# A change to a kernel

A Trainium2 kernel in raw Bass. Each change is traced through the code before it is run; then its result is given, and at the end why.

## The inputs

From the reference program:

~~~python
D_MODEL = 1024
BATCH = 1
SEQ = 512
DEPTH = 4
N_MIXERS = 3
N_MLA_LAYERS = (DEPTH + 2) // 3
N_SWA_LAYERS = (DEPTH + 1) // 3
N_FOX_LAYERS = DEPTH // 3
BLOCK = 128
NEG_INF = -1e30
RMS_EPS = 1e-6
LN_EPS = 1e-5
DEEPNORM_ALPHA = (2 * DEPTH) ** 0.25
DEEPNORM_BETA = (8 * DEPTH) ** -0.25
MLA_HEADS = 16
MLA_NOPE_DIM = 64
MLA_ROPE_DIM = 32
MLA_V_DIM = 64
MLA_Q_RANK = 384
MLA_KV_RANK = 256
ROPE_THETA = 10000.0
MLA_WIDTH = MLA_HEADS * MLA_V_DIM
MLA_IN = MLA_Q_RANK + MLA_KV_RANK + MLA_ROPE_DIM + MLA_WIDTH
SWA_Q_HEADS = 16
SWA_KV_HEADS = 4
SWA_GROUP = SWA_Q_HEADS // SWA_KV_HEADS
SWA_HEAD_DIM = 64
WINDOW = 128
SWA_WIDTH = SWA_Q_HEADS * SWA_HEAD_DIM
SWA_KV_WIDTH = SWA_KV_HEADS * SWA_HEAD_DIM
SWA_IN = 2 * SWA_WIDTH + 2 * SWA_KV_WIDTH
FOX_HEADS = 16
FOX_HEAD_DIM = 64
FOX_WIDTH = FOX_HEADS * FOX_HEAD_DIM
FOX_IN = 4 * FOX_WIDTH + FOX_HEADS
DEPTH_2 = 1
HEAD_DIM = 64
MIX_WIDTH = D_MODEL
GROUP_WIDTH = MIX_WIDTH // 4
CONV_WIDTH = 3
IDX_HEADS = 8
def setup_inputs(seed=0):
    out = dict(first_inputs(seed))
    for name, value in second_inputs(seed + 1).items():
        if name != "x":
            out[name + "_2"] = value
    return out
def setup_inputs(seed=0):
    import zlib
    import numpy as np
    out = dict(_drawn_inputs(seed))
    spreads = {}
    factors = {'mla_q_norm': 8.0, 'mla_kv_norm': 8.0, 'swa_sinks': 7.72, 'g_ple_2': 23.548}
    for name, (base, spread) in spreads.items():
        noise = np.random.default_rng([zlib.crc32(name.encode()), seed]).standard_normal(out[name].shape)
        drawn = base * np.exp(spread * noise) if base else spread * noise
        out[name] = jnp.asarray(drawn.astype(out[name].dtype))
    for name, factor in factors.items():
        out[name] = (out[name] * factor).astype(out[name].dtype)
    return out
~~~

## The kernel

This version passes the check below. Parts that the changes do not touch are left out, as marked.

~~~python
from contextlib import ExitStack
import numpy as np
import concourse.bass as bass
from concourse import mybir
F32 = mybir.dt.float32
F32R = mybir.dt.float32r
I32 = mybir.dt.int32
ALU = mybir.AluOpType
ACT = mybir.ActivationFunctionType
P = 128
S = 512
T = S // P
# ... lines 13 to 19 left out
BIG = 1e32
HD = 64
HEADS = 16
GROUP = 4
ROPE = 32
# ... lines 25 to 41 left out
CAUSAL_KEYS = [128, 256, 384, 512]
# ... lines 43 to 54 left out
def plan_units(w):
# ... lines 56 to 61 left out
    def rows(name, src, n, first=0):
        for k in range(first, first + n):
            units.append((name, 1, D, [(0, 0, D, src[k * P:(k + 1) * P, :])], 0))
    def mla(j):
# ... lines 66 to 74 left out
        def rope(g):
# ... lines 76 to 170 left out
def build(nc, w, consts, out):
    units = plan_units(w)
    ctx = ExitStack()
    with ctx:
        def sb(name, shape, dt=F32):
# ... lines 176 to 190 left out
        ident, ident_r = sb("ident", [P, P]), sb("ident_r", [P, P], F32R)
# ... lines 192 to 212 left out
        banks = ctx.enter_context(nc.psum_tensor("banks", [P, 8, S], F32))
        bank = [banks[:, i, :] for i in range(8)]
# ... lines 215 to 273 left out
        ps_done, ps_free = sem("ps_done"), sem("ps_free")
        pnb, pexp, pinv, pnorm = sem("pnb"), sem("pexp"), sem("pinv"), sem("pnorm")
        pt_done, pt_free = sem("pt_done"), sem("pt_free")
# ... lines 277 to 282 left out
        class Count:
            def __init__(self):
# ... lines 285 to 294 left out
                self.pair = self.sch = self.tch = self.spill = self.back = self.inv = 0
                self.early = False
# ... lines 297 to 302 left out
        for u, unit in enumerate(units):
# ... lines 304 to 314 left out
        class Head:
            def __init__(self, q, k, rows, vb, v, keys, scale, bias, dst, gate=None, sink=None, sel=False, packed=0):
                self.q, self.k, self.rows, self.vb, self.v, self.keys, self.scale = q, k, rows, VV[vb], v, keys, scale
                self.bias, self.dst, self.gate, self.sink, self.sel, self.p0 = bias, dst, gate, sink, sel, packed
                self.window = keys is WINDOW_KEYS
                self.at = [sum(keys[:t]) for t in range(T)]
                self.pn = [256, 256, 256, 128] if self.window else [512, 384, 256, 128]
                self.pt = [0, self.pn[0], self.pn[0] + self.pn[1] + 128, self.pn[0] + self.pn[1]]
            def score(self, b, t):
                return SB[b][:, self.at[t]:self.at[t] + self.keys[t]]
            def tiles(self, j):
                return range(j, min(j + 2, T) if self.window else T)
        class Pair:
            def __init__(self, q, k, vb, va, keys, scale, bias, dst, gate=None, sinks=None, rope=None, aug=None, sel=False):
                self.rope, self.aug, self.sel = rope, aug, sel
                self.q, self.k, self.vb, self.va, self.keys, self.scale = q, k, VV[vb], va, keys, scale
                self.bias, self.dst, self.gate, self.sinks = bias, dst, gate, sinks
                self.window = keys is WINDOW_KEYS
# ... lines 333 to 338 stand in the diff
                    for j in js:
                        self.pt[j] = n
# ... lines 341 to 346 stand in the diff
            def tiles(self, j):
                return range(j, min(j + 2, T) if self.window else T)
            def t_width(self, js):
                return sum(self.pn[j] for j in js)
        def causal(h):
            return lambda t: zmask[:, S - CAUSAL_KEYS[t]:S]
        def mla_pairs():
            return [Pair(3 + i % 2, i % 3, i // 2 % 2, [(i % 2 * 2 + x) * HD for x in range(2)], CAUSAL_KEYS, MLA_SCALE,
                         lambda t, x: zmask[:, S - CAUSAL_KEYS[t]:S], (OTh, OTl, MLA_OUT[i]), gate=i,
                         rope=(QKl if i % 2 else QKh)[:, 5 + i // 2 % 2, :]) for i in range(HEADS // 2)]
# ... lines 357 to 364 left out
        def rel_pairs():
            return [Pair(p, 4 + p, 1 - p // 2, [(p % 2 * 2 + x) * HD for x in range(2)], CAUSAL_KEYS, SCALE,
                         lambda t, x, p=p: G[:, (2 * p + x + 4) % 8, S - CAUSAL_KEYS[t]:S],
                         (OTh, OTl, (6, 7, 4, 5)[p]), sel=p >= 2) for p in range(4)]
        SEL = [None, misc[:, 0:256], misc[:, 256:640], misc[:, 640:1152]]
        WORK = SEL
        SEL_R = [None, OTl[:, 4, 0:256], OTh[:, 4, 0:384], OTh[:, 5, :]]
# ... lines 372 to 395 left out
        def _(pe):
# ... lines 397 to 459 left out
            def early_ln(*names):
                def early(turn):
                    open_half(names[0])
                    open_half(names[1])
                    turn(3)
                    open_half(names[2])
# ... lines 466 to 492 left out
            def value_half(parts, half):
                o = begin()
                for t in (2 * half, 2 * half + 1):
                    ts = slice(t * P, (t + 1) * P)
# ... lines 497 to 510 left out
            def attention(heads, between=None):
                a0 = c.head
                def scores(i):
                    hd, a = heads[i], a0 + i
                    r = slice(0, hd.rows)
                    if a in ready:
                        groups_stored(pe, ready[a])
                    if hd.rows == HD + 2 and i % 2 == 0 and i != 2:
                        pe.wait_ge(aug_in[i % 4 // 2], 16 * (4 * (i // GROUP) + (0 if i % 4 else 8)))
                    for t in (0, 2, 1, 3):
                        if t != 2 and a:
                            pe.wait_ge(s_free, 3 * (a - 1) + S_BANK[t] + 1)
                        ts = slice(t * P, (t + 1) * P)
                        ks = slice((t + 1) * P - hd.keys[t], (t + 1) * P)
                        mm = three(bank[S_BANK[t]][:, S_COL[t]:S_COL[t] + hd.keys[t]],
                                   QKh[r, hd.q, ts], QKl[r, hd.q, ts], QKh[r, hd.k, ks], QKl[r, hd.k, ks], True, True)
                        if t:
                            mm.then_inc(s_done, 1)
                def turn(i):
                    hd, a = heads[i], a0 + i
                    pe.wait_ge(p_done, a + 1)
                    for j in (0, 1, 3, 2):
                        if j != 3 and a:
                            pe.wait_ge(t_free, 3 * (a - 1) + j + 1)
                        for t in hd.tiles(j):
                            col = hd.at[t] + j * P - ((t + 1) * P - hd.keys[t])
                            o = (hd.pn[1] if j == 3 else 0) + (t - j) * P
                            mm = nc.tensor.transpose(bank[PT_BANK[j]][:, o:o + P], SB[a % 2][:, col:col + P], ident[:, :])
                        if j != 1:
                            mm.then_inc(t_done, 1)
                def mix(i):
                    hd, a = heads[i], a0 + i
                    o = begin()
                    if a in ready_v:
                        groups_stored(pe, ready_v[a])
                    pe.wait_ge(t_free, 3 * a + 3)
                    for j in range(T):
                        mm = nc.tensor.matmul(o[0:HD, j * P:j * P + hd.pn[j]], hd.vb[:, j, hd.v:hd.v + HD],
                                              PT[:, hd.pt[j]:hd.pt[j] + hd.pn[j]], start=(j == 0), stop=(j == T - 1),
                                              skip_group_check=True)
                    end(mm)
                scores(0)
                for i in range(len(heads)):
                    if i + 1 < len(heads):
                        scores(i + 1)
                    if between:
                        between(i)
                    turn(i)
                    if i:
# ... lines 560 to 566 stand in the diff
                    if not 0 <= i < n_pairs or ch >= len(pairs[i].s_chunks):
                        return
                    pr = pairs[i]
                    if ch == 0 and a0 + i in ready_q:
                        groups_stored(pe, ready_q[a0 + i])
                    if ch == 0 and a0 + i in ready_rope:
# ... lines 573 to 580 stand in the diff
                    for t in pr.s_chunks[ch]:
                        ts, ks, cols = at(t)
# ... lines 583 to 589 stand in the diff
                    if pr.sel:
                        pe.wait_ge(ident_round, 1)
                        pe.wait_ge(sel_done, max(pr.s_chunks[ch]))
                    for t in pr.s_chunks[ch]:
                        ts, ks, cols = at(t)
                        if pr.aug:
# ... lines 596 to 612 stand in the diff
                def turn(i, x, ch):
                    if i < 0 or ch >= len(pairs[i].t_chunks):
                        return
                    pr, a = pairs[i], a0 + i
# ... lines 617 to 622 stand in the diff
                            col = pr.at[t] + j * P - ((t + 1) * P - pr.keys[t])
                            mm = nc.tensor.transpose(bank[4 + c.tch % 2][:, o:o + P], SBP[a % 2][x][:, col:col + P], ident[:, :])
                            o += P
                    mm.then_inc(pt_done, 1)
                    c.tch += 1
                def mix(i):
                    if i < 0:
                        return
                    pr, a = pairs[i], a0 + i
                    o = begin()
                    if a in ready_pv:
                        groups_stored(pe, ready_pv[a])
                    pe.wait_ge(pt_free, t_first[i] + 2 * len(pr.t_chunks))
                    for j in range(T):
                        for x in range(2):
                            mm = nc.tensor.matmul(o[HD * x:HD * x + HD, j * P:j * P + pr.pn[j]],
                                                  pr.vb[:, j, pr.va[x]:pr.va[x] + HD],
                                                  PTP[x][:, pr.pt[j]:pr.pt[j] + pr.pn[j]], start=(j == 0), stop=(j == T - 1),
                                                  skip_group_check=True)
                    end(mm)
                    mixed_at[a] = c.g
                def step(i, n):
# ... lines 645 to 648 left out
                    elif n == 2:
                        scores(i + 2, 0)
# ... lines 651 to 654 left out
                    elif n == 5:
                        scores(i + 2, 1)
                    elif n == 6:
                        turn(i, 1, 1)
                    elif n == 7:
# ... lines 660 to 665 stand in the diff
                        points = [4]
                        def next_step():
                            if len(todo) >= points[0]:
                                step(i, todo.pop(0))
                            points[0] -= 1
                        ahead(0)
                        step(i, todo.pop(0))
                        step(i, todo.pop(0))
                        woven.append(next_step)
                        ahead(1)
                        ahead(2)
                        woven.pop()
                    for n in todo:
                        step(i, n)
                    fill(i, 1)
                    fill(i, 2)
                    scores(i + 2, 2)
                    mix(i)
                    fill(i, 3)
                c.pair += n_pairs
            def half_step(k, t, half, src, part, first, last):
                ah, al = src(k, slice(t * P, (t + 1) * P))
                hs = slice(half * S, (half + 1) * S)
                return three(bank[2 * t + half][:, :], ah, al, part[0][:, 0, hs], part[1][:, 0, hs], first, last)
# ... lines 690 to 698 left out
            def out_ahead(name, src, k, chunk_at=None):
                pe.wait_ge(ps_free, c.sch)
# ... lines 701 to 710 left out
            def out_rows(name, n, src, first=True, last=True, turned=None, turn_at=None, chunk_at=None, early=None):
# ... lines 712 to 715 left out
                for k in range(n - held):
                    ahead = k < len(begun)
# ... lines 718 to 722 left out
                    for t in range(T):
                        if ahead and t < 2:
                            continue
                        if paired and k == 0 and t == 2:
                            pe.wait_ge(pt_free, c.tch)
# ... lines 728 to 758 left out
            def turn_tile(t, src, ready=None):
# ... lines 760 to 764 left out
                for half in range(2):
                    for i in range(4):
                        ch = 4 * half + i
# ... lines 768 to 773 left out
            def mla(j):
# ... lines 775 to 799 left out
                def rope(g):
# ... lines 801 to 809 left out
                def keys(g):
                    kv.append(unit("kv_up"))
                    h, l = kv[-1]
                    for x in range(2):
                        o = begin()
                        for k in range(2):
                            mm = three(o[:, :], h[:, k, x * P:(x + 1) * P], l[:, k, x * P:(x + 1) * P],
                                       OTh[:, 3 + k, :], OTl[:, 3 + k, :], k == 0, k == 1)
                        end(mm)
                    ready_q[c.pair + 2 * g] = c.g
                def vals(g):
                    h, l = kv[-1]
                    for half in range(2):
                        o = begin()
                        for t in (2 * half, 2 * half + 1):
                            ts = slice(t * P, (t + 1) * P)
# ... lines 826 to 899 left out
            def fill(i, pos):
                if pos == 1 and i < 5:
                    pair_tile("q", i + 3)
                elif (pos == 2 and 0 <= i < 7) or (pos == 0 and i == -1):
                    tile("gate")
            pair_attention(swa_pairs(), fill, lambda k: out_ahead("out", of(OTh, OTl), k))
            vf = []
            def value_part(o, t, n):
                ts = slice(t * P, (t + 1) * P)
# ... lines 909 to 973 left out
            def idx_block(n):
                t, h0 = 1 + n // 2, n % 2 * 4
                keys = CAUSAL_KEYS[t]
# ... lines 977 to 983 left out
                for half in range(2):
                    for p, (qp, kp) in enumerate(((QKh, QKh), (QKh, QKl), (QKl, QKh))):
                        for x in range(2):
                            r = slice(HD * x, HD * x + HD)
                            mm = nc.tensor.matmul(bank[2 * half + x][:, 0:keys], qp[r, h0 // 2 + half, qs], kp[r, 4, 0:keys],
# ... lines 989 to 1012 left out
            def fill(i, pos):
                if pos == 0:
                    if i < 1:
                        pair_tile("q", i + 3)
                    elif i == 2:
                        value_half(parts, 1)
                        released()
                        released()
                        ready_pv[c.pair + 2] = c.g
                elif pos == 1:
                    if i < 1:
                        pair_tile("k", i + 3)
                    elif i == 1:
                        parts.extend([unit("v"), unit("v")])
                        value_half(parts, 0)
            def mixed_ahead(k):
                if k == 0:
                    pe.wait_ge(conv_lo, 2)
                out_ahead("out", src, k, chunk_at)
            def src(k, ts):
                return OTh[:, OUT_ORDER[k], ts], OTl[:, OUT_ORDER[k], ts]
# ... lines 1034 to 1040 stand in the diff
                row_step(k, t, of(XTh, XTl), ple[k], k == 0, False)
            def ple_early(turn):
                for k in range(4):
                    ple.append(unit("ple_gate"))
# ... lines 1045 to 1051 left out
            for lo, hi in ((0, KF_A), (KF_A, KF)):
# ... lines 1053 to 1056 left out
                out_rows("down", hi - lo, lambda k, ts: (ff_dst[lo + k][0][:, ff_dst[lo + k][2], ts],
                                                         ff_dst[lo + k][1][:, ff_dst[lo + k][2], ts]),
                         first=lo == 0, last=lo > 0, turned=lambda t: HT[t % 2], turn_at=TURNS["rms"], chunk_at=lambda k: ff_at[lo + k], early=ple_early)
# ... lines 1060 to 1081 left out
            def project(t):
# ... lines 1083 to 1091 left out
                ts = slice(t * P, (t + 1) * P)
# ... lines 1093 to 1112 left out
        def _(sp):
# ... lines 1114 to 1123 left out
            for u in range(NU):
# ... lines 1125 to 1138 left out
                if u == conv0 + 1:
                    sp.wait_ge(rel_dma, 16 * 8)
                    sp.wait_ge(xt_lo, mark["mixed"])
# ... lines 1142 to 1151 left out
        def _(act):
# ... lines 1153 to 1162 left out
            def early():
                split(c.u + LEAD)
                c.early = True
# ... lines 1166 to 1212 left out
            def attention(heads, between=None):
                a0 = c.head
                def exps(i):
                    hd, a = heads[i], a0 + i
                    b = a % 2
                    act.wait_ge(nb_done, a + 1)
                    for t in range(T):
                        sc = hd.score(b, t)
                        ins = nc.scalar.activation(sc, sc, ACT.Exp, bias=nb[:, b, t:t + 1], scale=hd.scale,
                                                   accum_out=rs[:, b, t:t + 1])
                    if hd.sink is not None:
                        ins = nc.scalar.activation(es[:, b, 0:4], nb[:, b, 0:4], ACT.Exp, bias=sink[:, hd.sink:hd.sink + 1])
                    ins.then_inc(exp_done, 1)
                def turned(i):
                    hd, a = heads[i], a0 + i
                    if i:
                        act.wait_ge(grp, c.g + 1)
                    for n, j in enumerate((0, 1, 2)):
                        act.wait_ge(t_done, 3 * a + n + 1)
                        width = hd.pn[j] + (P if j == 1 else 0)
                        nc.scalar.activation(PT[:, hd.pt[j]:hd.pt[j] + width], bank[PT_BANK[j]][:, 0:width], ACT.Copy)\
                            .then_inc(t_free, 1)
                def store(i):
                    hd = heads[i]
                    h, l, ch, r0 = hd.dst
                    o = group()
                    if hd.gate is None:
                        hi(h[r0:r0 + HD, ch, :], o[0:HD, :])
                    else:
                        from_tmp(h[r0:r0 + HD, ch, :], otmp[r0:r0 + HD, :])
                exps(0)
                for i in range(len(heads)):
                    if between:
                        between(i)
                    if i + 1 < len(heads):
                        if not c.early:
                            early()
                        exps(i + 1)
                    turned(i)
                    if i:
# ... lines 1253 to 1259 stand in the diff
                        return
                    pr, a = pairs[i], a0 + i
                    b, n0 = a % 2, 4 * x
                    act.wait_ge(pnb, 2 * a + x + 1)
                    for t in range(T):
                        sc = pr.score(b, x, t)
                        ins = nc.scalar.activation(sc, sc, ACT.Exp, bias=nb[:, b, n0 + t:n0 + t + 1], scale=pr.scale,
                                                   accum_out=rs[:, b, n0 + t:n0 + t + 1])
                    if pr.sinks is not None:
                        ins = nc.scalar.activation(es[:, b, n0:n0 + 4], nb[:, b, n0:n0 + 4], ACT.Exp,
                                                   bias=sink[:, pr.sinks[x]:pr.sinks[x] + 1])
                    ins.then_inc(pexp, 1)
                def norm(i, x):
                    if not 0 <= i < n_pairs or pairs[i].gate is not None:
                        return
                    pr, b = pairs[i], (a0 + i) % 2
                    c.inv += 1
                    act.wait_ge(pinv, c.inv)
                    for t in range(T):
# ... lines 1279 to 1290 stand in the diff
                                                 bank[4 + c.tch % 2][:, 0:width], ACT.Copy).then_inc(pt_free, 1)
                            c.tch += 1
                def store(i):
                    if i < 0:
                        return
                    pr = pairs[i]
                    h, l, ch = pr.dst
                    if pr.gate is None:
                        src = group()[:, :]
                        fill(i, 3)
                        nc.scalar.activation(h[:, ch, :], src, ACT.Copy).then_inc(po_hi, 1)
                    else:
                        c.g += 1
                        at_group[i] = c.g
                        fill(i, 3)
                def gated_high(i):
                    if i not in at_group:
                        return
                    h, l, ch = pairs[i].dst
                    g = at_group[i]
                    act.wait_ge(bank_free[(g - 1) % 2], (g + 1) // 2)
# ... lines 1312 to 1317 stand in the diff
                    fill(i, 0)
                    turned(i)
                    gated_high(i - 1)
                    if i not in exps_first:
                        exps(i + 1, 0)
                    if not c.early and 0 <= i < n_pairs - 1:
                        early()
                    fill(i, 5)
                    if i not in exps_first:
                        exps(i + 1, 1)
                    norm(i + 1, 0)
                    fill(i, 1)
                    norm(i + 1, 1)
# ... lines 1331 to 1333 left out
                    store(i)
                gated_high(n_pairs - 1)
                c.pair += n_pairs
# ... lines 1337 to 1344 left out
            def turned_tile(t, save=False):
                ts = slice(t * P, (t + 1) * P)
                for half in range(2):
                    act.wait_ge(xt_done, c.xt + 1)
                    c.xt += 1
                    nc.scalar.activation(XTh[:, 4 * half:4 * half + 4, ts],
                                         bank[2 * t + half][:, :].rearrange("p (k n) -> p k n", k=4), ACT.Copy)\
# ... lines 1352 to 1439 left out
            def rope_tables(j, n):
                rows = slice(ROPE * n, ROPE * n + ROPE)
                act.dma_start(COS[rows, :], consts["rope"][0:ROPE, :]).then_inc(rope_in[j], 16)
                act.dma_start(SIN[rows, :], consts["rope"][ROPE:2 * ROPE, :]).then_inc(rope_in[j], 16)
            def mla(j):
# ... lines 1445 to 1475 left out
                def rope(g):
# ... lines 1477 to 1481 left out
                def keys(g, x):
                    if x == 0:
                        advance()
                    hi(QKh[:, (2 * g + x) % 3, :], group()[:, :])
# ... lines 1486 to 1488 left out
                def fill(i, pos):
                    if i == -2:
                        if pos == 0:
                            rope(0)
                            query(0)
                            keys(0, 0)
                            keys(0, 1)
                            rotated(0)
                            vals(0)
                            query(1)
                    elif i % 2 and i < 5:
                        g = (i + 3) // 2
# ... lines 1501 to 1514 stand in the diff
                            vals(g)
                    elif pos == 1 and i < 7:
                        advance()
# ... lines 1518 to 1520 left out
                pair_attention(mla_pairs(), fill)
# ... lines 1522 to 1538 left out
            nc.scalar.activation(ident_r[:, :], ident[:, :], ACT.Copy).then_inc(ident_round, 1)
# ... lines 1540 to 1543 left out
            act.dma_start(misc[:, 0:256], consts["window"]).then_inc(win_in, 16)
# ... lines 1545 to 1563 left out
            def fill(i, pos):
                if pos == 1 and i < 5:
                    query_pair(i + 3)
                elif (pos == 2 and 0 <= i < 7) or (pos == 0 and i == -1):
                    advance()
                    gate(i + 1)
                elif pos == 3 and i >= 0:
                    rel_rows(i)
# ... lines 1572 to 1593 left out
            def aug_rows(g):
                rows = QKl if g % 2 else QKh
# ... lines 1596 to 1658 left out
            def idx_block(n):
                keys = CAUSAL_KEYS[1 + n // 2]
                for h in range(4):
# ... lines 1662 to 1666 left out
                    nc.scalar.activation(RELU[h][:, 0:keys], bank[h][:, 0:keys], ACT.Relu).then_inc(idx_r, 1)
# ... lines 1668 to 1709 left out
            def fill(i, pos):
                if pos == 0:
                    if i < 1:
                        pair_tile(i + 3)
                    elif i == 2:
                        values(1)
                elif pos == 1:
                    if i < 1:
                        pair_tile(i + 7)
                    elif i == 1:
                        advance()
# ... lines 1721 to 1727 stand in the diff
            rms_tail(KD, lambda t: x_spill[t])
            for lo, hi_m in ((0, KF_A), (KF_A, KF)):
                for m in range(lo, hi_m):
# ... lines 1731 to 1734 left out
                    h, l, ch = ff_dst[m]
                    from_tmp(h[:, ch, :])
                if lo == 0:
                    advance(hi_m)
                    act.wait_ge(w_mid, mark["y3"])
                    nc.scalar.activation(Y3[:, 0:S], bank[6][:, :], ACT.Copy).then_inc(y3, 1)
# ... lines 1741 to 1745 left out
            for t in range(T):
                act.wait_ge(y_done, c.tile + max(1, 2 * t))
                for half in range(2):
                    ins = nc.scalar.activation(G[:, 2 * t + half, :], bank[2 * t + half][:, :], ACT.Sigmoid)
                ins.then_inc(ple_sg, 1)
        @block.vector
        def _(dve):
# ... lines 1753 to 1757 left out
            def group():
                dve.wait_ge(grp, c.g + 1)
                c.g += 1
                return bank[place.get(c.g - 1, PROJ + (c.g - 1) % 2)]
# ... lines 1762 to 1798 left out
            def attention(heads, between=None):
                a0 = c.head
                def maxima(i):
# ... lines 1802 to 1828 left out
                def norm(i):
                    hd, a = heads[i], a0 + i
                    b = a % 2
                    dve.wait_ge(exp_done, a + 1)
                    if hd.sink is not None:
                        link(nc.vector.tensor_tensor(rs[:, b, 0:4], rs[:, b, 0:4], es[:, b, 0:4], ALU.add))
                    link(nc.vector.reciprocal(ri[:, b, 0:4], rs[:, b, 0:4]))
                    for t in range(T):
                        ins = nc.vector.tensor_scalar(hd.score(b, t), hd.score(b, t), ri[:, b, t:t + 1], None, ALU.mult)
                    ins.then_inc(p_done, 1)
                outs = {}
                def gated(i):
                    hd = heads[i]
                    o = outs[i] = (group(), c.g)
                    rows = slice(hd.dst[3], hd.dst[3] + HD)
                    if hd.gate is not None:
                        groups_stored(dve, c.g - 1)
                        nc.vector.scalar_tensor_tensor(otmp[rows, :], o[0][0:HD, :], 0.5, G[rows, hd.gate, :],
                                                       ALU.mult, ALU.mult)\
                            .then_inc(g_tmp, 1)
                def rest(i):
                    hd = heads[i]
                    h, l, ch, r0 = hd.dst
                    o, g = outs[i]
                    rows = slice(r0, r0 + HD)
                    src = o[0:HD, :] if hd.gate is None else otmp[rows, :]
                    lo(l[rows, ch, :], src, h[rows, ch, :]).then_inc(bank_free[(g - 1) % 2], 1)
                maxima(0)
                for i in range(len(heads)):
                    norm(i)
# ... lines 1859 to 1862 left out
                    if i + 1 < len(heads):
                        maxima(i + 1)
                    if i:
                        gated(i - 1)
                rest(len(heads) - 2)
                gated(len(heads) - 1)
# ... lines 1869 to 1875 stand in the diff
                    if not 0 <= i < n_pairs or ch >= len(pairs[i].s_chunks):
                        return
                    pr, a = pairs[i], a0 + i
                    b = a % 2
                    if ch == 0 and pr.window:
# ... lines 1881 to 1884 left out
                        link(ins)
                    dve.wait_ge(ps_done, c.sch + 1)
                    for x in range(2):
# ... lines 1888 to 1894 stand in the diff
                    c.sch += 1
                    if ch < len(pr.s_chunks) - 1:
                        return
                    dve.wait_ge(ps_free, c.sch)
# ... lines 1899 to 1906 left out
                def norm(i, x):
                    if not 0 <= i < n_pairs:
                        return
                    pr, a = pairs[i], a0 + i
                    b, ns = a % 2, slice(4 * x, 4 * x + 4)
                    dve.wait_ge(pexp, 2 * a + x + 1)
                    if pr.sinks is not None:
                        link(nc.vector.tensor_tensor(rs[:, b, ns], rs[:, b, ns], es[:, b, ns], ALU.add))
                    if pr.gate is None:
                        nc.vector.reciprocal(ri[:, b, ns], rs[:, b, ns]).then_inc(pinv, 1)
                        return
                    link(nc.vector.reciprocal(ri[:, b, ns], rs[:, b, ns]))
                    for t in range(T):
                        ins = nc.vector.tensor_scalar(pr.score(b, x, t), pr.score(b, x, t), ri[:, b, 4 * x + t:4 * x + t + 1],
                                                      None, ALU.mult, ALU.add, accum_out=unused[:, t:t + 1])
                    ins.then_inc(pnorm, 1)
                def mixed(i):
                    if i < 0:
                        return
                    pr, a = pairs[i], a0 + i
                    h, l, ch = pr.dst
# ... lines 1928 to 1938 left out
                def low_part(i, src):
                    h, l, ch = pairs[i].dst
                    dve.wait_ge(po_hi, a0 + i + 1)
                    return nc.vector.tensor_tensor(l[:, ch, :], src, h[:, ch, :].bitcast(F32), ALU.subtract)
                def gated_low(i):
# ... lines 1944 to 1949 stand in the diff
                    gated_low(i - 1)
                    fill(i, 4)
                    norm(i + 1, 0)
                    if i in norm_first:
                        norm(i + 1, 1)
                    fill(i, 1)
                    if i not in norm_last and i not in norm_first:
                        norm(i + 1, 1)
                    fill(i, 2)
                    maxima(i + 2, 2)
                    if i < 0:
                        fill(i, 3)
                    mixed(i)
                    if i in norm_last:
                        norm(i + 1, 1)
                    fill(i, 6)
                gated_low(n_pairs - 1)
                c.tch += 2 * len(pairs[0].t_chunks) * n_pairs
                c.pair += n_pairs
            def low(t):
                ts = slice(t * P, (t + 1) * P)
                for half in range(2):
                    dve.wait_ge(xt_hi, c.xt + 1)
                    c.xt += 1
                    ks = slice(4 * half, 4 * half + 4)
                    nc.vector.tensor_tensor(XTl[:, ks, ts], bank[2 * t + half][:, :].rearrange("p (k n) -> p k n", k=4),
                                            XTh[:, ks, ts].bitcast(F32), ALU.subtract).then_inc(xt_lo, 1)
# ... lines 1977 to 1984 left out
            def ln_tail(i):
# ... lines 1986 to 2010 left out
                def norm(n):
                    if n == 0:
                        dve.wait_ge(gain_in, 16)
                    h_norm(n, ROWS[n], V[:, :, :].rearrange("p a b -> p (a b)"))
# ... lines 2015 to 2057 left out
            def mla(j):
# ... lines 2059 to 2100 left out
                def rope(g):
# ... lines 2102 to 2111 left out
                def low_rope(g, p):
                    rows = (QKl if p else QKh)[:, 5 + g % 2, :]
                    dve.wait_ge(g_hi, hi_rope[g] + p)
                    for x in range(2):
                        r = HD * x + ROPE * p
                        o = HD * x + ROPE * (1 - p)
                        ins = nc.vector.tensor_tensor(rows[o:o + ROPE, :], RA[r:r + ROPE, :], rows[r:r + ROPE, :].bitcast(F32), ALU.subtract)
                    ins.then_inc(rope_done, 1)
                def keys(g, x):
                    o = group()
                    stored(lo(QKl[:, (2 * g + x) % 3, :], o[:, :], QKh[:, (2 * g + x) % 3, :]))
                def fill(i, pos):
                    if i == -2:
                        if pos == 0:
                            rope(0)
                            query(0)
                            rope_sum()
                            keys(0, 0)
                            keys(0, 1)
# ... lines 2131 to 2135 left out
                            if j:
                                dve.wait_ge(x_out, 16 * T * 3)
                    elif i % 2 and i < 5:
                        g = (i + 3) // 2
# ... lines 2140 to 2155 stand in the diff
                            low_rope(g, 0)
                            c.g += 2
                        elif pos == 6:
                            low_rope(g, 1)
# ... lines 2160 to 2165 left out
                pair_attention(mla_pairs(), fill, norm_last=(1, 3))
# ... lines 2167 to 2188 left out
            def fill(i, pos):
                if pos == 0 and i == -2:
                    dve.wait_ge(x_out, 16 * T)
                elif pos == 1 and i < 5:
                    query_pair(i + 3)
                elif (pos == 2 and 0 <= i < 7) or (pos == 0 and i == -1):
                    gate(i + 1)
                    gate_at[i + 1] = c.g
            pair_attention(swa_pairs(), fill, norm_first=(-1,))
            ln_tail(1)
            for rows in (QKh, QKl):
                for slot in (6, 7):
                    nc.vector.memset(rows[:, slot, :].bitcast(F32), 1.0).then_inc(fx_m, 1)
# ... lines 2202 to 2273 left out
            def top(n):
                for _ in range(min(n, len(rounds))):
# ... lines 2276 to 2278 left out
                    if t not in rounds:
                        nc.vector.tensor_scalar(SEL_R[t], WORK[t], TAKEN / 2, NEG, ALU.is_gt, ALU.mult).then_inc(sel_done, 1)
# ... lines 2281 to 2326 left out
            def fill(i, pos):
# ... lines 2328 to 2334 left out
                elif pos == 1:
                    if i < 0:
                        top(2)
                    if i < 1:
                        pair_tile(i + 7)
                    elif i == 1:
# ... lines 2341 to 2347 stand in the diff
                    c.g += 1
                    o = group()
                    groups_stored(dve, c.g - 1)
                    h, l, ch = ff_dst[m]
                    nc.vector.tensor_tensor(otmp[:, :], o[:, :], SG[m % 2], ALU.mult).then_inc(g_tmp, 1)
                    stored(lo(l[:, ch, :], otmp[:, :], h[:, ch, :]))
                if lo_m == 0:
                    dve.wait_ge(w_mid, mark["y3"])
                    nc.vector.tensor_copy(Y3[:, S:2 * S], bank[7][:, :]).then_inc(y3, 1)
# ... lines 2357 to 2361 left out
            for t in range(T - 1):
# ... lines 2363 to 2366 left out
                for half in range(2):
                    hs = slice(half * S, half * S + S)
                    ins = nc.vector.tensor_tensor(YT[:, hs], bank[2 * t + half][:, :], G[:, 2 * t + half, :], ALU.mult)
# ... lines 2370 to 2374 left out
            for n, (lo, hi) in enumerate(LAST_PIECES):
                dve.wait_ge(y_done, c.tile + 2 * T + n)
                link(nc.vector.tensor_tensor(YT[:, lo:hi], bank[LAST_BANKS[n]][:, 0:hi - lo],
# ... lines 2378 to 2465 left out
def tables():
# ... lines 2467 to 2475 left out
    rope = np.concatenate([cos, cos, -sin, sin])
    dist = q + P - np.arange(2 * P)[None, :]
    window = np.where((dist >= 0) & (dist < P), dist, BIG).astype(f)
# ... lines 2479 to 2490 left out
def kernel(**inputs):
    cols = {n: np.asarray(inputs[n]) for n in ("mla_q_norm", "mla_kv_norm", "fox_b_f", "pool_scale_2", "rel_bias_2", "conv_w_2")}
# ... lines 2493 to 2512 left out
~~~

## The check

Each version is built for the chip and then run in the instruction-level simulator with its race detector on. The run must end, and the outputs must be finite and agree with the reference within bounds. A version can fail by a data race, a semaphore race, a deadlock, NaN or inf, wrong values, a read of memory that it has not written, or a refusal by the build. The simulator fills memory that was never written with NaN and refuses most reads of bytes that still belong to an earlier tile.

## Change 1, to the kernel above

~~~diff
--- before.py
+++ after.py
@@ -333,6 +333,7 @@
                 self.at = [sum(keys[:t]) for t in range(T)]
                 self.pn = [256, 256, 256, 128] if self.window else [512, 384, 256, 128]
                 self.s_chunks = [(0, 1), (2, 3)] if self.window else [(2, 0), (1,), (3,)] if sel else [(2, 0), (3,), (1,)]
+                self.apart = not self.window and not sel
                 self.t_chunks = [(0, 1), (2, 3)] if self.window else [(0,), (1, 3), (2,)]
                 self.pt, n = {}, 0
                 for js in self.t_chunks:
@@ -341,6 +342,8 @@
                         n += self.pn[j]
             def score(self, b, x, t):
                 return SBP[b][x][:, self.at[t]:self.at[t] + self.keys[t]]
+            def s_bank(self, ch, n):
+                return 2 * ch if self.apart else 2 * (n % 2)
             def s_col(self, t):
                 ts = next(ts for ts in self.s_chunks if t in ts)
                 return sum(self.keys[u] for u in ts[:ts.index(t)])
@@ -560,7 +563,7 @@
                         mix(i - 1)
                 mix(len(heads) - 1)
                 c.head += len(heads)
-            def pair_attention(pairs, fill, ahead):
+            def pair_attention(pairs, fill, ahead, spread=True):
                 a0, n_pairs = c.pair, len(pairs)
                 t_first = [c.tch + 2 * len(pairs[0].t_chunks) * i for i in range(n_pairs)]
                 def scores(i, ch):
@@ -573,8 +576,14 @@
                         pe.wait_ge(rope_done, ready_rope[a0 + i])
                     if ch == 0 and pr.aug and i % 2 == 0:
                         pe.wait_ge(aug_in[pr.aug[2]], 16 * 4)
-                    if c.sch >= 2:
+                    if pr.apart:
+                        if c.sch >= 3:
+                            pe.wait_ge(ps_free, c.sch - 2)
+                        if ch == 2 and c.tch:
+                            pe.wait_ge(pt_free, c.tch)
+                    elif c.sch >= 2:
                         pe.wait_ge(ps_free, c.sch - 1)
+                    b0 = pr.s_bank(ch, c.sch)
                     def at(t):
                         return (slice(t * P, (t + 1) * P), slice((t + 1) * P - pr.keys[t], (t + 1) * P),
                                 slice(pr.s_col(t), pr.s_col(t) + pr.keys[t]))
@@ -583,7 +592,7 @@
                         for n, (qp, kp) in enumerate(((QKh, QKh), (QKh, QKl), (QKl, QKh))):
                             for x in range(2):
                                 r = slice(HD * x, HD * x + HD)
-                                mm = nc.tensor.matmul(bank[2 * (c.sch % 2) + x][:, cols], qp[r, pr.q, ts], kp[r, pr.k, ks],
+                                mm = nc.tensor.matmul(bank[b0 + x][:, cols], qp[r, pr.q, ts], kp[r, pr.k, ks],
                                                       start=n == 0 and t == pr.s_chunks[ch][0],
                                                       stop=n == 2 and pr.rope is None and not pr.aug and not (pr.sel and t),
                                                       skip_group_check=True)
@@ -596,17 +605,17 @@
                             rows, r0, _ = pr.aug
                             for x in range(2):
                                 r = slice(HD * x + r0, HD * x + r0 + 4)
-                                mm = nc.tensor.matmul(bank[2 * (c.sch % 2) + x][:, cols], rows[r, 6, ts], rows[r, 7, ks],
+                                mm = nc.tensor.matmul(bank[b0 + x][:, cols], rows[r, 6, ts], rows[r, 7, ks],
                                                       start=False, stop=True, skip_group_check=True)
                         if pr.sel and t:
                             for x in range(2):
-                                mm = nc.tensor.matmul(bank[2 * (c.sch % 2) + x][:, cols], ident_r[:, :], SEL_R[t],
+                                mm = nc.tensor.matmul(bank[b0 + x][:, cols], ident_r[:, :], SEL_R[t],
                                                       start=False, stop=True, skip_group_check=True)
                         if pr.rope is not None:
                             for n, kp in enumerate((QKh, QKl)):
                                 for x in range(2):
                                     r = slice(HD * x, HD * x + HD)
-                                    mm = nc.tensor.matmul(bank[2 * (c.sch % 2) + x][:, cols], pr.rope[r, ts], kp[r, 7, ks],
+                                    mm = nc.tensor.matmul(bank[b0 + x][:, cols], pr.rope[r, ts], kp[r, 7, ks],
                                                           start=False, stop=n == 1, skip_group_check=True)
                     mm.then_inc(ps_done, 1)
                     c.sch += 1
@@ -617,6 +626,8 @@
                     pe.wait_ge(pnorm, 2 * a + x + 1)
                     if c.tch >= 2:
                         pe.wait_ge(pt_free, c.tch - 1)
+                    if pr.apart and x == 0 and ch == 0:
+                        pe.wait_ge(ps_free, c.sch)
                     o = 0
                     for j in pr.t_chunks[ch]:
                         for t in pr.tiles(j):
@@ -660,6 +671,23 @@
                         turn(i, 1, 2)
                 for i in range(-2, n_pairs):
                     fill(i, 0)
+                    if spread and 0 <= i < n_pairs - 1:
+                        step(i, 0)
+                        step(i, 1)
+                        fill(i, 1)
+                        step(i, 3)
+                        step(i, 4)
+                        if pairs[i].window:
+                            step(i, 6)
+                        fill(i, 2)
+                        if not pairs[i].window:
+                            step(i, 6)
+                            step(i, 7)
+                        for ch in range(3):
+                            scores(i + 2, ch)
+                        mix(i)
+                        fill(i, 3)
+                        continue
                     todo = [0, 1, 4, 2, 3, 6, 5, 7] if pairs[0].window and i == 0 else list(range(8))
                     if i == n_pairs - 1:
                         todo = [n for n, ch in ((0, 0), (1, 1), (3, 2), (4, 0), (6, 1), (7, 2)) if ch < len(pairs[i].t_chunks)]
@@ -1034,7 +1062,7 @@
             def chunk_at(k):
                 return at_mixed if k < 4 else mixed_at[c.pair - 8 + k]
             pe.wait_ge(idx_r, 24)
-            pair_attention(rel_pairs(), fill, mixed_ahead)
+            pair_attention(rel_pairs(), fill, mixed_ahead, spread=False)
             out_rows("out", KD, src, turned=lambda t: HT[t % 2], turn_at=TURNS["rms"], chunk_at=chunk_at, early=early_ff)
             ple = []
             def ple_step(k, t):
@@ -1253,7 +1281,7 @@
                         store(i - 1)
                 store(len(heads) - 1)
                 c.head += len(heads)
-            def pair_attention(pairs, fill, exps_first=()):
+            def pair_attention(pairs, fill, exps_first=(), spread=True):
                 a0, n_pairs = c.pair, len(pairs)
                 def exps(i, x):
                     if not 0 <= i < n_pairs:
@@ -1279,12 +1307,14 @@
                         sc = pr.score(b, x, t)
                         ins = nc.scalar.activation(sc, sc, ACT.Copy, scale=ri[:, b, 4 * x + t:4 * x + t + 1])
                     ins.then_inc(pnorm, 1)
-                def turned(i):
+                def turned(i, *only):
                     if i < 0:
                         return
                     pr = pairs[i]
                     for x in range(2):
-                        for js in pr.t_chunks:
+                        for ch, js in enumerate(pr.t_chunks):
+                            if only and (x, ch) not in only:
+                                continue
                             act.wait_ge(pt_done, c.tch + 1)
                             width = pr.t_width(js)
                             nc.scalar.activation(PTP[x][:, pr.pt[js[0]]:pr.pt[js[0]] + width],
@@ -1312,6 +1342,25 @@
                     nc.scalar.activation(h[:, ch, :], otmp[:, :], ACT.Copy).then_inc(po_hi, 1)
                 at_group = {}
                 for i in range(-2, n_pairs):
+                    if spread and 0 <= i < n_pairs - 1:
+                        fill(i, 0)
+                        turned(i, (0, 0), (0, 1))
+                        gated_high(i - 1)
+                        exps(i + 1, 0)
+                        if not c.early:
+                            early()
+                        fill(i, 5)
+                        fill(i, 1)
+                        if pairs[i].window:
+                            turned(i, (1, 0), (1, 1))
+                        else:
+                            turned(i, (0, 2), (1, 0))
+                        exps(i + 1, 1)
+                        fill(i, 2)
+                        if not pairs[i].window:
+                            turned(i, (1, 1), (1, 2))
+                        store(i)
+                        continue
                     if i in exps_first:
                         exps(i + 1, 0)
                         exps(i + 1, 1)
@@ -1501,14 +1550,12 @@
                         if pos == 5:
                             rope(g)
                             query(i + 3)
-                            if i > 0:
-                                keys(g, 0)
                         elif pos == 1:
                             if i < 0:
                                 advance()
                                 gate(2)
-                                keys(g, 0)
                         elif pos == 2:
+                            keys(g, 0)
                             keys(g, 1)
                             rotated(g)
                         elif pos == 3:
@@ -1721,7 +1768,7 @@
                         values(0)
                 elif pos == 5 and i == 2:
                     advance()
-            pair_attention(rel_pairs(), fill, (2,))
+            pair_attention(rel_pairs(), fill, (2,), spread=False)
             groups_stored(act, c.g)
             reload(lambda t: x_spill[t], ROWS[0])
             vectors(4, w["g_mix_post_2"][0], w["g_ffn_pre_2"][0])
@@ -1869,7 +1916,7 @@
                 rest(len(heads) - 1)
                 c.head += len(heads)
             gate_at = {}
-            def pair_attention(pairs, fill, norm_last=(), norm_first=()):
+            def pair_attention(pairs, fill, norm_last=(), norm_first=(), spread=True):
                 a0, n_pairs = c.pair, len(pairs)
                 t_first = [c.tch + 2 * len(pairs[0].t_chunks) * i for i in range(n_pairs)]
                 def maxima(i, ch):
@@ -1888,7 +1935,7 @@
                         if ch == 0 and i >= 2:
                             dve.wait_ge(pt_done, t_first[i - 2] + (x + 1) * len(pr.t_chunks))
                         for t in pr.s_chunks[ch]:
-                            o = bank[2 * (c.sch % 2) + x][:, pr.s_col(t):pr.s_col(t) + pr.keys[t]]
+                            o = bank[pr.s_bank(ch, c.sch) + x][:, pr.s_col(t):pr.s_col(t) + pr.keys[t]]
                             ins = nc.vector.tensor_tensor_reduce(pr.score(b, x, t), o, pr.bias(t, x), 1.0, -3e38,
                                                                  ALU.add, ALU.max, mx[:, b, 4 * x + t:4 * x + t + 1])
                     ins.then_inc(ps_free, 1)
@@ -1944,6 +1991,22 @@
                     if i >= 0 and pairs[i].gate is not None:
                         low_part(i, otmp[:, :]).then_inc(po_lo, 1)
                 for i in range(-2, n_pairs):
+                    if spread and 0 <= i < n_pairs - 1:
+                        fill(i, 0)
+                        gated_low(i - 1)
+                        fill(i, 4)
+                        norm(i + 1, 0)
+                        fill(i, 1)
+                        fill(i, 2)
+                        if i not in norm_last:
+                            norm(i + 1, 1)
+                        for ch in range(3):
+                            maxima(i + 2, ch)
+                        mixed(i)
+                        if i in norm_last:
+                            norm(i + 1, 1)
+                        fill(i, 6)
+                        continue
                     fill(i, 0)
                     maxima(i + 2, 0)
                     maxima(i + 2, 1)
@@ -2140,16 +2203,13 @@
                         if pos == 4:
                             rope(g)
                             query(i + 3)
-                            if i > 0:
-                                keys(g, 0)
                             rope_sum()
                         elif pos == 1:
                             if i < 0:
                                 gate(2)
                                 gate_at[2] = c.g
                         elif pos == 2:
-                            if i < 0:
-                                keys(g, 0)
+                            keys(g, 0)
                             keys(g, 1)
                             rope_high(g)
                         elif pos == 3:
@@ -2341,7 +2401,7 @@
                         c.g += 1
                 elif pos == 3 and i == -1:
                     top(48)
-            pair_attention(rel_pairs(), fill)
+            pair_attention(rel_pairs(), fill, spread=False)
             rms_tail(4)
             for lo_m, hi_m in ((0, KF_A), (KF_A, KF)):
                 for m in range(lo_m, hi_m):
~~~

### Trace

1. Hunks, in the diff's order.
- Pair gains `apart`: true for causal pairs without `sel`. `s_bank` gives banks 0, 2, 4 by chunk when apart, else `2 * (n % 2)`.
- PE `pair_attention` gains `spread=True`. `scores` waits on `ps_free` and `pt_free` differently and takes `b0`; four matmul groups write `bank[b0 + x]`.
- PE `turn` gains a `ps_free` wait for `x == 0 and ch == 0`.
- PE loop gains a spread branch for `0 <= i < n_pairs - 1`. The rel call opts out.
- ACT: `turned(i, *only)`, a spread branch, `keys(g, 0)` moved to pos 2, rel opts out.
- DVE: maxima read `pr.s_bank`, a spread branch, `keys(g, 0)` moved to pos 2, rel opts out.

2. Banks, PE against DVE. Apart chunks are (2,0), (3,), (1,), on banks 0-1, 2-3, 4-5. Widths are 384+128=512, 512 and 256 columns, so each half fits one bank. PE and DVE both call `s_bank(ch, c.sch)` with the same ch and a c.sch advanced once per chunk, so writer and reader agree. Only chunk 2 is new on banks 4-5, which `turn` also uses as `4 + c.tch % 2`.

3. Is reuse of a score bank guarded? Chunk number s (from 0) reuses the bank of s-3, whose release brings `ps_free` to s-2. The line is `pe.wait_ge(ps_free, c.sch - 2)`. For s=3 the wait is 1 (chunk 0 read); s=5 waits 3 (chunk 2 read); s=23 waits 21. Exact. `ps_free` is raised by DVE alone, on the last x=1 instruction, and VectorE is strict FIFO.

4. At a layer boundary the previous chunk could sit in another bank parity. Before the out projection `out_ahead` does `pe.wait_ge(ps_free, c.sch)`, so every earlier score chunk has been read before PE goes further. The weaker first waits of the next layer are covered by that.

5. Banks 4-5 between scores and transposes. Scores after transposes: `if ch == 2 and c.tch: pe.wait_ge(pt_free, c.tch)`, meaning all ACT copies are finished. Transposes after scores: `turn(i,0,0)` waits `ps_free >= c.sch`. At i=0, c.sch is 6, met by maxima(1,2) in DVE's iteration -1. At i=1, c.sch is 9, met by maxima(2,2) in DVE's iteration 0. At the last i (7) no scores follow and c.sch is 24, already met. Later turns of the pair have no new scores between them, because spread puts all three chunks after `step(i, 7)`. In the unspread iterations -2 and -1 no turn runs. In the last one no scores run and `ahead` takes banks 0-3; rows t=2 wait `pt_free`. TensorE completes matmuls in order, so the `pt_done` increment on a chunk's last transpose covers the whole chunk.

6. Could the order deadlock? Steps 0, 1, 3, 4, 6, 7 are turns (0,0), (0,1), (0,2), (1,0), (1,1), (1,2); the definitions are partly left out, but the `todo` pairs for the last i show them. MLA at i=0:
- PE: fill0, turns 00, 01, fill1, 02, 10, fill2, 11, 12, scores(2), mix, fill3.
- ACT: fill0, copies 00, 01, gated_high, exps(1,0), fill5, fill1, copies 02, 10, exps(1,1), fill2, copies 11, 12, store.
- DVE: fill0, gated_low, fill4, norm(1,0), fill1, fill2, norm(1,1), maxima(2,*), mixed, fill6.

7. Follow the waits. A turn waits for the copy two back (`pt_free, c.tch - 1`): 02 needs 00 and 10 needs 01, both copied before ACT fill5. So PE reaches fill2 with no further copy. Turn 11 needs copy 02, which ACT makes before its fill2, and 12 needs copy 10. ACT's fill2 needs groups that PE issues in fill1 or fill2, before 11. scores(2,2) needs all six copies; ACT makes 11 and 12 after fill2 and before store. exps(1,0) waits `pnb`, from DVE's previous iteration. norm(1,0) waits exps(1,0), which ACT runs before fill5. No cycle.

8. Window pairs. PE runs 00, 01, fill1, 10, 11, fill2; `step(i, 3)` is turn(0,2) and returns because ch is past two chunks. ACT copies 00, 01, then 10, 11 after fill1. Turns 10 and 11 need copies 00 and 01. `scores(i, 2)` and `maxima(i, 2)` return at once. No cycle.

9. Copy counter on ACT: `if only and (x, ch) not in only: continue` skips without moving c.tch. Each call takes a consecutive run (00 01, 02 10, 11 12), so c.tch and its bank follow PE's order. PTP is overwritten by copy 00 of pair i after `pt_done` of turn(i,0,0), which PE issues after mix(i-1); in-order completion closes that reuse.

10. `norm_last` is (1, 3). At i=1 DVE runs maxima(3,*), mixed(1), then norm(2,1). mix(1) needs scores(3) and copies of pair 1, neither needing norm(2,1). The next turn(2,1,0) waits `pnorm` after it. maxima(3) touches buffer half 1 and norm(2,1) half 0, so statistics do not collide. maxima ch 0 waits `pt_done` for all turns of pair i before overwriting SBP.

11. Group order after moving `keys(g, 0)`. ACT and DVE formerly took rope, query, keys 0 (at 5/4), then keys 1; now rope, query, keys 0, keys 1, with gate(2) still between query and keys at i=-1. Nothing else takes a group between the old and new places, so `c.g` and `g_hi` keep their sequence. PE's MLA `fill` is left out.

12. Why does the move matter? If PE issues keys in fill1, keys 0 and keys 1 need the banks of rope and query, freed in fill5/fill4, and ACT then takes the keys in fill2 after copies 02 and 10, which PE supplies before its own fill2. Two groups may be outstanding, so this closes.

13. Slots written earlier than scores(i+2)? At i=1, keys of pairs 4, 5 go to slots 1, 2, while scores(3) reads slot 0; pair 2's slot 2 was read in iteration 0, before these groups on PE. query(4) goes to slot 3, scores(3) reads slot 4. At i=3, keys go to slots 0, 1 and scores(5) reads 2. Rope g=2 writes slot 5 while pair 3 reads slot 6. Clear. Values come in fill3, after mix.

14. SWA is the case where scores(i+2) formerly ended before fill1 and now follow it. query_pair(i+3) is written first; only a slot shared by neighbouring pairs would clash. The `swa_pairs` mapping is left out, as are the fox fills and the `place` banks. For non-window pairs the old code already ran scores(i+2,2) after fill2.

15. ACT's spread branch drops `norm`, which returns unless `gate is None`. MLA has gates, SWA fills gates, and the rel pairs, without gates, use `spread=False`. DVE's spread branch drops explicit `fill(i, 3)`, which the old code made only for `i < 0`, so the spread range loses nothing.

16. Weighing. No printed line gives a fault. The riskiest new access is scores chunk 2 writing banks 4-5, closed by `pe.wait_ge(pt_free, c.tch)` on one side and `pe.wait_ge(ps_free, c.sch)` in turn(·,0,0) on the other. What stays open lies in unseen fills and slots. The forecast is that the version should pass.

Verdict before the run: it passes the check (chance of passing: 77 in 100).

### Result

The version passed the check. It also gave the right result on a Trainium2 chip.

## Why change 1 passed

A near version failed with a data race:

~~~text
PsumBankConflict: PSUM bank conflict (core 0): PE WRITE(banks) and the earlier DVE READ(banks) both use PSUM bank 4, partitions 0-31, and nothing orders them: the earlier instruction is DVE instruction #727 and engine PE is only synchronized with DVE instructions through #725.
[cut]
~~~

From that version to this one:

~~~diff
--- before.py
+++ after.py
@@ -577,9 +577,9 @@
                     if ch == 0 and pr.aug and i % 2 == 0:
                         pe.wait_ge(aug_in[pr.aug[2]], 16 * 4)
-                    if pr.apart and ch == 2:
-                        if c.tch:
+                    if pr.apart:
+                        if c.sch >= 3:
+                            pe.wait_ge(ps_free, c.sch - 2)
+                        if ch == 2 and c.tch:
                             pe.wait_ge(pt_free, c.tch)
-                    elif pr.apart and ch == 1 and c.sch >= 3:
-                        pe.wait_ge(ps_free, c.sch - 2)
                     elif c.sch >= 2:
                         pe.wait_ge(ps_free, c.sch - 1)
~~~

The riskiest place is the reuse of banks 4 and 5 by chunk 2 of the second pair. `return 2 * ch if self.apart else 2 * (n % 2)` puts chunk 2 there. With the counters at 0, the first two pairs are scored in iterations -2 and -1, where `turn` returns, so its `pe.wait_ge(ps_free, c.sch)` does not run between them.

Chunk 5 (`c.sch` = 5) then overwrites what DVE reads for chunk 2, whose release makes `ps_free` 3. The line `pe.wait_ge(ps_free, c.sch - 2)` waits for exactly 3.

The near version gave `ch == 2` only `pe.wait_ge(pt_free, c.tch)`, skipped at `c.tch` 0. Its chunk 3 fell to `c.sch - 1` = 2 and its chunk 4 waited for 2. Its `ps_free` waits thus showed PE only that chunks 0 and 1 were read, not chunk 2. The message shows a missing order of this kind: a PE write to bank 4, an earlier DVE read #727, synchronization only through #725. The message does not name the pair, but the wait in `turn`, which both versions have, orders this read for later pairs, so only the startup pairs of a `pair_attention` call are left.

From the third pair on, the wait in `turn` also covers the old read. The deciding rule is in the message and in the Trainium skill's PSUM page: two engines on one bank and quadrant must be ordered by a semaphore.

The trace in hindsight. The forecast was right. Step 3 decided it: "s=5 waits 3 (chunk 2 read)" is the very wait that the near version lacks. For the MLA pairs the widths 512, 512 and 256, the waits 1, 3 and 21 and the counts 6, 9 and 24 recount correctly. Step 5's reason, that `spread` puts no new scores between a pair's turns, is false for the first two rel pairs, which are `apart` (`sel=p >= 2`) but run with `spread=False`. The scores that run between their turns belong to the `sel` pairs, which stay on banks 0 to 3, so banks 4 and 5 are still safe. Step 16 names only `pt_free` and the wait in `turn` as closing lines; those order score chunks against transposes, and the startup reuse between two score chunks rests on step 3's line. Step 4 leaned on `out_ahead` for MLA, whose call of `pair_attention` on PE is left out; the last pair's own `ps_free` wait covers the MLA end as well. Steps 12 and 14 rested on left-out fills and slots; the pass settles these in the simulator, and the chip run gave the right result.

To carry over. When score chunks move to a rotation of three bank pairs, check for every chunk, startup pairs included, that the writer waits on the reader's release of the chunk three back. A wait on the semaphore of another engine that has not itself waited for that read, or a wait skipped while its count is 0, does not order that read.
